# A change to a kernel

A Trainium2 kernel in raw Bass for eight cores. Each change is traced through the code before it is run; then its result is given, and at the end why.

## The inputs

From the reference program:

~~~python
D_MODEL = 1024
BATCH = 8
SEQ = 4096
DEPTH = 1
HEAD_DIM = 64
DIL_PAIRS = ((128, 1), (512, 4), (2048, 16))
DIL_HEADS_PER_GROUP = 4
DIL_HEADS = DIL_HEADS_PER_GROUP * len(DIL_PAIRS)
DIL_WIDTH = DIL_HEADS * HEAD_DIM
DIL_OUT = DIL_HEADS_PER_GROUP * HEAD_DIM
DIL_QBLOCK = 64
NA_HEADS = 8
NA_WIDTH = NA_HEADS * HEAD_DIM
GRID_W = 64
NA_KH_MAX = 8
NA_KW = 16
NA_QC = 16
NA_KC = NA_QC + NA_KW
N_EXPERTS = 16
EC_CAPACITY_FACTOR = 2
EXPERT_FF = 1024
ROPE_THETA = 10000.0
EPS = 1e-6
SPLIT_SIZES = (DIL_WIDTH, DIL_WIDTH, DIL_WIDTH, NA_WIDTH, NA_WIDTH, NA_WIDTH, D_MODEL, D_MODEL)
IN_COLS = sum(SPLIT_SIZES)
SPLIT_POINTS = tuple(sum(SPLIT_SIZES[:i + 1]) for i in range(len(SPLIT_SIZES) - 1))
def setup_inputs(seed: int = 0) -> dict:
    key = jax.random.key(seed)
    ks = jax.random.split(key, 16)
    f32 = jnp.float32
    def nrm(k, shape, scale):
        return jax.random.normal(k, shape, f32) * scale
    def gain(k, shape):
        return 1.0 + 0.05 * jax.random.normal(k, shape, f32)
    L = DEPTH
    return {
        'x': nrm(ks[0], (BATCH, SEQ, D_MODEL), 1.0),
        'norm1_g': gain(ks[1], (L, D_MODEL)),
        'w_in': nrm(ks[2], (L, D_MODEL, IN_COLS), D_MODEL ** -0.5),
        'dil_q_norm_g': gain(ks[3], (L, HEAD_DIM)),
        'dil_k_norm_g': gain(ks[4], (L, HEAD_DIM)),
        'na_q_norm_g': gain(ks[5], (L, HEAD_DIM)),
        'na_k_norm_g': gain(ks[6], (L, HEAD_DIM)),
        'na_rpb': nrm(ks[7], (L, NA_HEADS, 2 * NA_KH_MAX - 1, 2 * NA_KW - 1), 0.1),
        'w_dil_branch': nrm(ks[8], (L, DIL_OUT, D_MODEL), DIL_OUT ** -0.5),
        'w_na_branch': nrm(ks[9], (L, NA_WIDTH, D_MODEL), NA_WIDTH ** -0.5),
        'w_out': nrm(ks[10], (L, D_MODEL, D_MODEL), D_MODEL ** -0.5),
        'norm2_g': gain(ks[11], (L, D_MODEL)),
        'w_router': nrm(ks[12], (L, D_MODEL, N_EXPERTS), D_MODEL ** -0.5),
        'w_gate': nrm(ks[13], (L, N_EXPERTS, D_MODEL, EXPERT_FF), D_MODEL ** -0.5),
        'w_up': nrm(ks[14], (L, N_EXPERTS, D_MODEL, EXPERT_FF), D_MODEL ** -0.5),
        'w_down': nrm(ks[15], (L, N_EXPERTS, EXPERT_FF, D_MODEL), EXPERT_FF ** -0.5),
    }
~~~

## The kernel

This version passes the check below. Parts that the changes do not touch are left out, as marked.

~~~python
import itertools
import numpy as np
from contextlib import ExitStack
import concourse.bass as bass
import concourse.mybir as mybir
from concourse.bass_utils import run_bass_kernel_spmd
F32 = mybir.dt.float32
BF16 = mybir.dt.bfloat16
I32 = mybir.dt.int32
U32 = mybir.dt.uint32
AF = mybir.ActivationFunctionType
ALU = mybir.AluOpType
AX = mybir.AxisListType
S = 4096
D = 1024
# ... lines 16 to 31 left out
NA_ECOLS = _o
C_IDENT, C_BONES, C_RMAT, C_ONES, C_TRIU = 0, 128, 256, 384, 512
# ... lines 34 to 41 left out
def host_consts():
# ... lines 43 to 56 left out
    q2 = np.arange(512)[None, :] % 256
# ... lines 58 to 73 left out
    cosT = np.tile(cos, (4, 1))
    sinT = np.tile(sin, (4, 1))
    negm = np.zeros((128, NA_ECOLS), np.float32)
# ... lines 77 to 100 left out
CW = 256
PRE = [1, 2, 3, 4, 6, 7, 9, 10, 12, 14]
def build_program():
    nc = bass.Bass("TRN2", target_bir_lowering=False)
    def din(name, shape, dt=F32):
        return nc.dram_tensor(name, list(shape), dt, kind="ExternalInput").ap()
    def dscr(name, shape, dt):
        return nc.dram_tensor(name, list(shape), dt, kind="Internal").ap()
# ... lines 109 to 112 left out
    g2_d = din("g2rep", [128, D])
# ... lines 114 to 116 left out
    negm_d = din("negm", [128, NA_ECOLS])
# ... lines 118 to 120 left out
    wo_d = din("w_out", [D, D])
    wr_d = din("w_router", [D, 32])
# ... lines 123 to 127 left out
    sgT_d = dscr("sgT", [2048, S], BF16)
    v_d = dscr("vtok", [S, 1280], BF16)
    h2_d = dscr("h2", [S, D], BF16)
    wcv_d = dscr("wcv", [len(PRE), 3, 128, 8, D], BF16)
    uid = [0]
    def sbuf(es, name, shape, dtype):
        uid[0] += 1
        return es.enter_context(nc.sbuf_tensor("sb%d_%s" % (uid[0], name), list(shape), dtype))
    def psum(es, name, shape, dtype):
        uid[0] += 1
        return es.enter_context(nc.psum_tensor("ps%d_%s" % (uid[0], name), list(shape), dtype))
    def sring(es, name, n, shape, dtype):
        return [sbuf(es, "%s%d" % (name, i), shape, dtype) for i in range(n)]
# ... lines 141 to 146 stand in the diff
            return [sem("%s%d" % (name, i)) for i in range(n)]
        cst = sbuf(es, "cst", [128, C_TOTAL], F32)
        cstb = sbuf(es, "cstb", [128, C_IOTA], BF16)
# ... lines 150 to 154 left out
        ident_b = cstb[:, C_IDENT:C_IDENT + 128]
# ... lines 156 to 172 left out
        N_CONV = 24 * len(PRE)
        conv_at = iter(range(N_CONV))
        def convert_next(e, n):
# ... lines 176 to 206 stand in the diff
        a_ln = sem("a_ln")
        a_rr = sem("a_rr")
        a_xn = sem("a_xn")
# ... lines 210 to 212 left out
        w_ld = sems("w_ld", 4)
        b_mm = sem("b_mm")
        b_vact = sem("b_vact")
        b_vdve = sem("b_vdve")
        b_sig = sem("b_sig")
        b_sq = sem("b_sq")
        b_ms = sem("b_ms")
        b_ln = sem("b_ln")
        b_rstd = sem("b_rstd")
        b_nrm = sem("b_nrm")
        b_rot = sem("b_rot")
        b_t1 = sem("b_t1")
        b_t2 = sem("b_t2")
        b_add = sem("b_add")
        stg_st = sems("stg_st", NSTG)
        vst_st = sems("vst_st", NVST)
        chunks = []
        for (nm, c0, wd) in W_SEGS:
# ... lines 231 to 233 left out
        for tb in range(8):
# ... lines 235 to 237 left out
        NB1 = len(itemsB)
        for ci, (nm, col0, off) in enumerate(chunks):
# ... lines 240 to 249 left out
        NB = len(itemsB)
        first_of = {}
        chunk_end = {}
        for (n, ci, kd, a, b) in itemsB:
            first_of.setdefault(ci, n)
            chunk_end[ci] = n + 1
        nv_act, nv_dve, ng, nq, nd, nst, nvs, npair = {}, {}, {}, {}, {}, {}, {}, {}
        c_va = c_vd = c_g = c_q = c_d = c_vs = c_pair = 0
        c_st = [0] * NSTG
        for (n, ci, kd, a, b) in itemsB:
# ... lines 260 to 266 left out
            if kd == 'g':
                c_g += 1
            if kd in 'nd':
                c_q += 1
            if kd == 'd':
                c_d += 1
            if kd != 'v':
                npair[n] = c_pair
                if b % 2 == 0:
                    c_st[c_pair % NSTG] += 1
                nst[n] = c_st[c_pair % NSTG]
# ... lines 278 to 283 stand in the diff
            return vst[v_slot(n, j) % NVST][:, j % 4, :]
        def v_free(e, n, j):
            k = v_slot(n, j)
            if k > NVST:
                e.wait_ge(vst_st[k % NVST], 16 * ((k - 1) // NVST))
        def stage(n, tb):
            return stg[npair[n] % NSTG][:, (tb % 2) * 512:(tb % 2) * 512 + 512]
        def stg_free(e, n, tb):
            if tb % 2 == 0 and nst[n] > 1:
                e.wait_ge(stg_st[npair[n] % NSTG], 16 * (nst[n] - 1))
        def psA_free(e, n):
            _, ci, kd, a, b = itemsB[n]
            if kd == 'v' and a % 2 == 0:
                e.wait_ge(b_vact, nv_act[n])
            elif kd == 'v':
                e.wait_ge(b_vdve, nv_dve[n])
            elif kd == 'g':
                e.wait_ge(b_sig, ng[n])
            else:
                e.wait_ge(b_nrm, nq[n])
        def load_wchunk(e, ci):
            nm, col0, off = chunks[ci]
            if ci >= 4:
                e.wait_ge(b_mm, chunk_end[ci - 4])
            e.dma_start(out=wbf[ci % 4][:],
                        in_=win_d[:, col0:col0 + CW].rearrange("(c p) n -> p c n", p=128)).then_inc(w_ld[ci % 4], 16)
        def load_x(e, t):
            if t >= 6:
                e.wait_ge(a_xn, t - 5)
            e.dma_start(out=xt[t % 6][:], in_=x_d[t * 128:(t + 1) * 128, :]).then_inc(a_xld[t % 6], 16)
        def A_norm_act(e, t):
# ... lines 315 to 318 left out
            e.activation(out=junk[:], in_=xt[k][:], func=AF.Square, accum_out=ss[k][:]).then_inc(a_ss, 1)
# ... lines 320 to 322 left out
            e.activation(out=ll[k][:], in_=ss[k][:], func=AF.Ln, scale=1.0 / D, bias=EPS).then_inc(a_ln, 1)
# ... lines 324 to 337 left out
        def B_v_sp(e, n, j):
            nm, col0, off = chunks[itemsB[n][1]]
# ... lines 340 to 481 left out
        def B_dve(e):
            e.wait_ge(cs_ld, 32)
            for i in range(NB1, NB + 3):
# ... lines 485 to 488 left out
                if NB1 <= i - 1 < NB:
                    n, ci, kd, j, tb = itemsB[i - 1]
                    if kd in 'nd':
# ... lines 492 to 502 left out
                        if chunks[ci][0] == 'kn':
                            a_ = psA[n % 4][:].rearrange("p (a m j) -> p m a j", a=8, m=4)
                            r_ = rstd[q % 2][:].rearrange("p (a m j) -> p m a j", a=8, m=4)
                            for m in range(4):
                                ins = e.scalar_tensor_tensor(out=dst[:, m * 128:(m + 1) * 128].rearrange("p (a j) -> p a j", j=16),
                                                             in0=a_[:, m], scalar=gcol, in1=r_[:, m], op0=ALU.mult, op1=ALU.mult)
                            ins.then_inc(b_nrm, 1)
                        else:
                            e.scalar_tensor_tensor(out=dst, in0=psA[n % 4][:], scalar=gcol, in1=rstd[q % 2][:],
                                                   op0=ALU.mult, op1=ALU.mult).then_inc(b_nrm, 1)
                if NB1 <= i - 3 < NB:
                    n, ci, kd, j, tb = itemsB[i - 3]
                    if kd == 'd':
# ... lines 516 to 519 left out
                        e.tensor_tensor(out=t2[d % 2][:], in0=rotps[d % 2][:], in1=sinT[:, tb * 512:(tb + 1) * 512],
                                        op=ALU.mult).then_inc(b_t2, 1)
                        e.wait_ge(b_t2, d)
                        e.wait_ge(b_t1, d)
                        stg_free(e, n, tb)
                        e.tensor_tensor(out=stage(n, tb), in0=t1[d % 2][:], in1=t2[d % 2][:], op=ALU.add).then_inc(b_add, 1)
        def B_pool(e):
            e.wait_ge(cs_ld, 32)
            for i in range(NB1, NB + 3):
# ... lines 529 to 532 left out
                if NB1 <= i - 3 < NB:
                    n, ci, kd, j, tb = itemsB[i - 3]
                    if kd == 'd':
                        d = nd[n]
                        e.wait_ge(b_nrm, nq[n])
                        if d > 2:
                            e.wait_ge(b_add, d - 2)
                        e.tensor_tensor(out=t1[d % 2][:], in0=qnb[d % 4][:], in1=cosT[:, tb * 512:(tb + 1) * 512],
                                        op=ALU.mult).then_inc(b_t1, 1)
                    if n % 2 == 0:
                        e.wait_ge(b_mm, n + 1)
                        convert_next(e, 1)
        def B_sp(e):
            for i in range(NB1, NB + 3):
# ... lines 547 to 552 stand in the diff
                        e.wait_ge(b_sig, ng[n])
                        B_store(e, n, sgT_d, SG_ROW[nm] + off + j * 128, tb)
                if NB1 <= i - 1 < NB:
                    n, ci, kd, j, tb = itemsB[i - 1]
                    nm, col0, off = chunks[ci]
                    if kd == 'n' and tb % 2 == 1:
                        e.wait_ge(b_nrm, nq[n])
                        B_store(e, n, qkT_d, QK_ROW[nm] + off + j * 128, tb)
                if NB1 <= i - 3 < NB:
                    n, ci, kd, j, tb = itemsB[i - 3]
                    nm, col0, off = chunks[ci]
                    if kd == 'd' and tb % 2 == 1:
                        e.wait_ge(b_add, nd[n])
                        B_store(e, n, qkT_d, QK_ROW[nm] + off + j * 128, tb)
# ... lines 567 to 590 stand in the diff
        esC.close()
        ones64 = cstb[:, C_ONES:C_ONES + 64]
        qd_ld = sems("qd_ld", 2)
        vg_ld = sems("vg_ld", 2)
        c_s = sem("c_s")
        c_exp = sem("c_exp")
        c_win = sem("c_win")
        c_y = sem("c_y")
        c_d = sem("c_d")
        c_ln = sem("c_ln")
        c_rd = sem("c_rd")
        c_yT = sem("c_yT")
        pairs = [(g, hp) for g in range(3) for hp in range(2)]
        itemsC = [(pi, r, jj) for pi, (g, hp) in enumerate(pairs) for r in range(GD[g]) for jj in range(S // GD[g] // 256)]
        NC_ = len(itemsC)
        end_c = {pi: max(n for n in range(NC_) if itemsC[n][0] == pi) + 1 for pi in range(6)}
        NWIN = 8 * 6
# ... lines 608 to 611 left out
        def c_pieces(n):
# ... lines 613 to 615 left out
            for a in range(2):
                j = 2 * jj + a
                lo, seen, hi = max(0, 128 * j - 64), (128 * j + 64 if j else 0), min(L, 128 * j + 192)
                for f, t in ((lo, seen), (seen, hi)):
                    while f < t:
                        t1 = min(t, (f // 512 + 1) * 512)
# ... lines 622 to 630 left out
        def C_load_V(e, g):
            d = GD[g]
            nblk = S // d // 128
            for r in range(d):
                e.dma_start(out=Vg[g % 2][:, r * nblk:(r + 1) * nblk, :],
                            in_=v_d[:, g * 256:(g + 1) * 256].rearrange("(j p r) c -> r p j c", p=128, r=d)[r]).then_inc(vg_ld[g % 2], 16)
        def C_load_pair(e, pi):
            g, hp = pairs[pi]
            k_ = pi % 2
            row = (4 * g + 2 * hp) * 64
            if pi >= 2:
# ... lines 642 to 651 stand in the diff
            C_load_pair(e, 3)
            e.wait_ge(c_win, 16)
# ... lines 654 to 661 stand in the diff
                    pi, r, jj = itemsC[i]
                    g, hp = pairs[pi]
                    d = GD[g]
                    k_ = pi % 2
                    L = S // d
                    if i == 0 or itemsC[i - 1][0] != pi:
                        e.wait_ge(qd_ld[k_], 32 * (pi // 2 + 1))
                    if i >= 2:
                        e.wait_ge(c_exp, i - 1)
                    sp_ = sps[i % 2]
                    q3 = qD[k_][:].rearrange("p (u r) -> p r u", r=d)
# ... lines 673 to 687 left out
                    ins.then_inc(c_s, 1)
                n = i - 1
                if n >= 0:
                    pi, r, jj = itemsC[n]
                    g, hp = pairs[pi]
# ... lines 693 to 695 left out
                    e.wait_ge(c_exp, n + 1)
                    for k, (a, f, w, win, o) in enumerate(c_pieces(n)):
                        first, last = c_first[win] == (n, k), c_last[win] == (n, k)
                        if first and win >= 2:
                            e.wait_ge(c_y, win - 1)
                            e.wait_ge(c_d, win - 1)
                        for bank, is_den in ((yo[win % 2], False), (do[win % 2], True)):
                            for s_ in range(2):
# ... lines 704 to 706 left out
                                ins = e.matmul(bank[ps_, o:o + w], lhsT=lhsT, rhs=pt[n % 3][:, s_, f:f + w], start=first, stop=last)
                        if last:
                            ins.then_inc(c_win, 1)
# ... lines 710 to 714 left out
            if g == 1:
                return buf.rearrange("p (u r) -> p r u", r=d)[:, w // 2, (w % 2) * 512:(w % 2) * 512 + 512]
            return buf.rearrange("p (u r) -> p r u", r=d)[:, 2 * w:2 * w + 2, :]
# ... lines 718 to 724 stand in the diff
                    f, t = c_cols(i)
                    e.wait_ge(c_s, i + 1)
                    e.activation(out=pt[i % 3][:, :, f:t], in_=sps[i % 2][:, :, f:t], func=AF.Exp, scale=0.125).then_inc(c_exp, 1)
                while nw < NWIN and c_last[nw][0] <= i - 2:
                    if nw >= 32:
                        z = nw - 32
                        e.wait_ge(c_d, nw + 1)
                        if z:
                            e.wait_ge(c_rd, z)
                        e.activation(out=lnd[:], in_=dsum[nw % 2][:], func=AF.Ln).then_inc(c_ln, 1)
                        e.wait_ge(c_ln, z + 1)
                        if z >= 2:
                            e.wait_ge(c_yT, z - 1)
                        e.activation(out=rdC[nw % 2][:], in_=lnd[:], func=AF.Exp, scale=-1.0).then_inc(c_rd, 1)
# ... lines 739 to 744 stand in the diff
                    e.wait_ge(c_win, w + 1)
                    ya, da = c_tokens(yacc[hp][:], w), c_tokens(dacc[hp][:], w)
                    yp, dp = c_like(yo[w % 2][:], w), c_like(do[w % 2][:], w)
                    if g == 0:
                        e.tensor_copy(out=da, in_=dp).then_inc(c_d, 1)
                        e.tensor_copy(out=ya, in_=yp).then_inc(c_y, 1)
                    elif g == 1:
                        e.wait_ge(c_d, 8 * hp + 8)
                        e.wait_ge(c_y, 8 * hp + 8)
                        e.tensor_tensor(out=da, in0=dp, in1=da, op=ALU.add).then_inc(c_d, 1)
                        e.tensor_tensor(out=ya, in0=yp, in1=ya, op=ALU.add).then_inc(c_y, 1)
                    else:
                        e.wait_ge(c_d, 16 + 8 * hp + 8)
                        e.wait_ge(c_y, 16 + 8 * hp + 8)
# ... lines 759 to 761 left out
                        e.tensor_tensor(out=c_like(dsum[w % 2][:], w), in0=dp, in1=da, op=ALU.add).then_inc(c_d, 1)
                        e.tensor_tensor(out=c_like(ysum[w % 2][:], w), in0=yp, in1=ya, op=ALU.add).then_inc(c_y, 1)
                z = w - 1 - 32
                if z >= 0:
                    g, hp = pairs[(w - 1) // 8]
                    e.wait_ge(c_rd, z + 1)
                    e.wait_ge(c_y, w)
# ... lines 769 to 799 stand in the diff
        d_eh = sem("d_eh")
        d_s = sem("d_s")
        d_exp = sem("d_exp")
        d_blk = sem("d_blk")
        d_ln = sem("d_ln")
# ... lines 805 to 812 left out
        def na_high(i):
            return (4, 8, 0) if i == 0 else ((7, 8, 0) if i < 7 else (7, 4, 0))
        def D_load_pair(e, hp):
# ... lines 816 to 847 stand in the diff
            ncol, c0 = NA_NCOL[m], NA_COL0[m]
            if first and blk >= 2:
                e.wait_ge(d_att, blk - 1)
            seen = NA_COL0[m - 1] + NA_NCOL[m - 1] - c0 if fresh and m else 0
            spans = [(0, seen), (seen, ncol)] if seen else [(0, ncol)]
            for is_den in (False, True):
                bank = (db if is_den else yb)[blk % 2]
                for (f, t) in spans:
# ... lines 856 to 868 stand in the diff
                    hp, i, m = G // 32, (G % 32) // 4, G % 4
                    k_ = hp % 2
                    if G % 32 == 0:
                        e.wait_ge(d_eh, 2 * hp + 2)
                        e.wait_ge(q2_ld[k_], 32 * (hp // 2 + 1))
# ... lines 874 to 878 left out
                    q3 = q2[k_][:].rearrange("p (r c) -> p r c", c=64)
# ... lines 880 to 884 left out
                    for s_ in range(2):
                        for hf in range(2):
                            ps_ = slice(64 * hf, 64 * hf + 64)
                            ins = e.matmul(sp_[ps_, s_, 0:w], lhsT=ident8[:, 64 * hf:64 * hf + 64],
                                           rhs=Eh[(2 * hp + s_) % 4][:, vo:vo + w], start=False, stop=True)
                    ins.then_inc(d_s, 1)
                n = G - 5
                if n >= 0:
                    hp, i, m = n // 32, (n % 32) // 4, n % 4
                    D_pv(e, n, na_high(i), hp * 9 + i + 1, fresh=True, first=(m == 0), last=(m == 3 and i == 7))
                n = G - 1
# ... lines 896 to 910 stand in the diff
                    i, m = (G % 32) // 4, G % 4
                    w = NA_NROW[i] * NA_NCOL[m]
                    e.wait_ge(d_s, G + 1)
                    e.activation(out=ptn[G % 6][:, :, 0:w], in_=spn[G % 2][:, :, 0:w], func=AF.Exp, scale=0.125).then_inc(d_exp, 1)
                n = G - 5
                if n >= 0 and n % 4 == 0 and (n % 32) // 4 >= 1:
                    B = (n // 32) * 9 + (n % 32) // 4
# ... lines 918 to 923 stand in the diff
                    if B >= 2:
# ... lines 925 to 932 stand in the diff
                nr = 4 if b in (0, 8) else 8
                t0 = 0 if b == 0 else (8 * b - 4) * 64
                e.wait_ge(d_blk, B + 1)
# ... lines 936 to 940 left out
                e.reciprocal(out=rdn[B % 2][:, 0:256], in_=db[B % 2][:, 0:4, :]).then_inc(d_rd, 1)
                e.wait_ge(d_rd, B + 1)
                if nr == 8:
# ... lines 944 to 975 stand in the diff
        xt2_ld = sems("xt2_ld", 2)
        out_st = sems("out_st", 2)
        h2_st = sems("h2_st", 2)
        e_br = sem("e_br")
        e_m = sem("e_m")
# ... lines 981 to 995 left out
        def tile_at(u, off):
            t = (u - off) // 4
            return t if (u - off) % 4 == 0 and 0 <= t < NT else None
# ... lines 999 to 1008 stand in the diff
                    e.wait_ge(e_h2b, t + 1)
                    e.dma_start(out=h2_d[t * 128:(t + 1) * 128, :], in_=h2b[t % 2][:]).then_inc(h2_st[t % 2], 16)
                t = tile_at(u, 21)
                if t is not None:
                    e.wait_ge(e_x1, 2 * t + 2)
                    e.dma_start(out=out_d[t * 128:(t + 1) * 128, :], in_=x1[t % 2][:]).then_inc(out_st[t % 2], 16)
                t = tile_at(u, 16)
                if t is not None:
                    if t >= 2:
                        e.wait_ge(e_x1, 2 * t - 2)
# ... lines 1019 to 1026 stand in the diff
                    tb, j = q // 16, q % 16
                    ob, hf = j // 2, j % 2
                    e.wait_ge(e_m, 2 * (q + 1))
                    if tb >= 2 and j == 0:
                        e.wait_ge(e_px, 8 * (tb - 1))
                    e.tensor_tensor(out=mT[tb % 2][:, ob, hf * 256:(hf + 1) * 256], in0=m1[q % 2][:], in1=m2[q % 2][:],
                                    op=ALU.add).then_inc(e_mT, 1)
        def E_dve(e):
            e.wait_ge(d_att, NBLK)
            e.wait_ge(wr_ld, 32)
            for u in range(NU):
                t = tile_at(u, 24)
                if t is not None:
                    k_ = t % 3
                    e.wait_ge(e_rs, t + 1)
                    e.reciprocal(out=rr2[k_][:], in_=rs2[k_][:]).then_inc(e_rr, 1)
# ... lines 1043 to 1046 left out
                    e.scalar_tensor_tensor(out=h2f[t % 2][:], in0=x1[t % 2][:], scalar=rr2[k_][:, 0:1], in1=g2r[:],
                                           op0=ALU.mult, op1=ALU.mult).then_inc(e_h2f, 1)
                t = tile_at(u, 21)
                if t is not None:
# ... lines 1051 to 1055 left out
                    for ch in range(2):
                        csl = slice(ch * 512, (ch + 1) * 512)
                        e.wait_ge(e_px, 2 * t + ch + 1)
                        e.tensor_tensor(out=x1[t % 2][:, csl], in0=psX[ch][:], in1=xt2[t % 2][:, csl], op=ALU.add).then_inc(e_x1, 1)
                q = half_at(u, 1)
                if q is not None:
# ... lines 1062 to 1065 left out
                    e.wait_ge(sg_ld[tb % 2], 16 * (tb // 2 + 1))
# ... lines 1067 to 1072 left out
        def E_pe(e):
# ... lines 1074 to 1076 left out
            for u in range(NU):
# ... lines 1078 to 1103 left out
                if t is not None:
                    tb, a = t // 4, t % 4
                    if t == 0:
                        e.wait_ge(wo_ld, 128)
# ... lines 1108 to 1116 left out
                if q is not None:
# ... lines 1118 to 1122 left out
                    if q >= 2:
                        e.wait_ge(e_m, 2 * (q - 1))
                    for c in range(2):
                        e.matmul(bk[:, 0:256], lhsT=PA[:, c, osl], rhs=yAT[:, c, tsl], start=(c == 0), stop=(c == 1))
                    for c in range(4):
                        ins = e.matmul(bk[:, 256:512], lhsT=PB[:, c, osl], rhs=attnT[:, c, tsl], start=(c == 0), stop=(c == 3))
# ... lines 1129 to 1141 stand in the diff
                    e.wait_ge(e_lT, t + 1)
                    if t >= 2:
                        e.wait_ge(e_lg, t - 1)
                    e.copy(out=lS[t % 2][:], in_=lTp[:, 0:128]).then_inc(e_lS, 1)
                t = tile_at(u, 28)
                if t is not None:
                    for hf in range(2):
# ... lines 1149 to 1151 left out
                        e.copy(out=h2T[t % 2][:, hf * 4:hf * 4 + 4, :], in_=tpF[hf][:]).then_inc(e_h2T, 1)
                t = tile_at(u, 26)
                if t is not None:
# ... lines 1155 to 1157 left out
                    e.copy(out=h2b[t % 2][:], in_=h2f[t % 2][:]).then_inc(e_h2b, 1)
                t = tile_at(u, 22)
                if t is not None:
# ... lines 1161 to 1164 left out
                    e.activation(out=junk2[:], in_=x1[t % 2][:], func=AF.Square, accum_out=ss2[k_][:]).then_inc(e_ss, 1)
                    e.wait_ge(e_ss, t + 1)
                    if t >= 3:
# ... lines 1168 to 1174 stand in the diff
                e.wait_ge(out_st[k], 16 * 16)
                e.wait_ge(h2_st[k], 16 * 16)
        esG = ExitStack()
        wgu = sring(esG, "wgu", 4, [128, 8, D], BF16)
        wdn = sring(esG, "wdn", 2, [128, 8, D], BF16)
# ... lines 1180 to 1232 left out
        def F_dve(e):
            nv = [0]
            def step(ins):
# ... lines 1236 to 1621 left out
def kernel(x, norm1_g, w_in, dil_q_norm_g, dil_k_norm_g, na_q_norm_g, na_k_norm_g, na_rpb,
           w_dil_branch, w_na_branch, w_out, norm2_g, w_router, w_gate, w_up, w_down):
    x = np.asarray(x, np.float32)
    consts, cosT, sinT, negm, dri, dci = host_consts()
# ... lines 1626 to 1631 left out
    shared = dict(w_in=f(w_in[0]), g1=g1, gv=gv, g2rep=g2rep, consts=consts, cosT=cosT, sinT=sinT,
                  negm=negm, nabias=nabias, w_dil_branch=f(w_dil_branch[0]), w_na_branch=f(w_na_branch[0]),
# ... lines 1634 to 1644 left out
~~~

## The check

Each version is built for the chip and then run in the instruction-level simulator with its race detector on. The run must end, and the outputs must be finite and agree with the reference within bounds. A version can fail by a data race, a semaphore race, a deadlock, NaN or inf, wrong values, a read of memory that it has not written, or a refusal by the build. The simulator fills memory that was never written with NaN and refuses most reads of bytes that still belong to an earlier tile. The race detector takes semaphore waits and drains, with what follows from them, as order. Queue order serves between TensorE's matmuls and transposes, except in the row-tile case below; on another engine it does not order a compute instruction's write after an earlier compute instruction's read, whatever the distance. It also counts as data races, when nothing orders them, two engines on one PSUM bank and 32-partition quadrant, reads included; two matmuls from different row tiles of one tiling mode into one bank and quadrant; and two Pool instructions in which different Q7 cores both read or both write the same 16 partitions, the cores being counted from each operand's start partition. A wait on an engine's compute instruction covers its earlier compute instructions. Most reads of SBUF or PSUM bytes last written under another tensor's name are refused, padding included.

## Change 1, to the kernel above

~~~diff
--- before.py
+++ after.py
@@ -141,6 +141,13 @@
     def pring(es, name, n, shape, dtype):
         return [psum(es, "%s%d" % (name, i), shape, dtype) for i in range(n)]
     with ExitStack() as es:
+        def place(off, name, shape, dtype):
+            with ExitStack() as t:
+                if off:
+                    sbuf(t, "gap", [128, off // 2], BF16)
+                return sbuf(t, name, shape, dtype)
+        def places(off, step, name, n, shape, dtype):
+            return [place(off + step * i, "%s%d" % (name, i), shape, dtype) for i in range(n)]
         def sem(name):
             return es.enter_context(nc.semaphore(name))
         def sems(name, n):
@@ -176,31 +183,32 @@
             for k in itertools.islice(conv_at, n):
                 convert(e, k)
         NSTG, NVST = 8, 8
+        KB = 1024
+        cosT = place(16 * KB, "cosT", [128, S], F32)
+        sinT = place(48 * KB, "sinT", [128, S], F32)
+        wbf = places(0, 4 * KB, "wbf", 4, [128, 8, CW], BF16)
+        vst = places(32 * KB, 2 * KB, "vst", NVST, [128, 4, CW], BF16)
+        hT = place(64 * KB, "hT", [128, 8, S], BF16)
+        stg = places(128 * KB, 2 * KB, "stg", NSTG, [128, 1024], BF16)
+        xt = places(144 * KB, 4 * KB, "xt", 6, [128, D], F32)
+        xn = places(168 * KB, 2 * KB, "xn", 3, [128, D], BF16)
+        junk = place(174 * KB, "junk", [128, D], BF16)
+        ss = places(176 * KB, 32, "ss", 6, [128, 1], F32)
+        ll = places(176 * KB + 192, 32, "ll", 6, [128, 1], F32)
+        rr = places(176 * KB + 384, 32, "rr", 6, [128, 1], F32)
+        sqb = places(144 * KB, KB, "sqb", 3, [128, 512], BF16)
+        lnb = places(147 * KB, 2 * KB, "lnb", 2, [128, 512], F32)
+        rstd = places(151 * KB, 2 * KB, "rstd", 2, [128, 512], F32)
+        qnb = places(155 * KB, KB, "qnb", 4, [128, 512], BF16)
+        t1 = places(159 * KB, 2 * KB, "t1", 2, [128, 512], F32)
+        t2 = places(163 * KB, 2 * KB, "t2", 2, [128, 512], F32)
         esB = ExitStack()
-        hT = sbuf(esB, "hT", [128, 8, S], BF16)
-        cosT = sbuf(esB, "cosT", [128, S], F32)
-        sinT = sbuf(esB, "sinT", [128, S], F32)
-        wbf = sring(esB, "wbf", 4, [128, 8, CW], BF16)
-        vst = sring(esB, "vst", NVST, [128, 4, CW], BF16)
         psA = pring(esB, "psA", 4, [128, 512], F32)
         esA = ExitStack()
-        xt = sring(esA, "xt", 6, [128, D], F32)
-        junk = sbuf(esA, "junk", [128, D], BF16)
-        ss = sring(esA, "ss", 6, [128, 1], F32)
-        ll = sring(esA, "ll", 6, [128, 1], F32)
-        rr = sring(esA, "rr", 6, [128, 1], F32)
-        xn = sring(esA, "xn", 3, [128, D], BF16)
         tp = pring(esA, "tp", 2, [128, 8, 128], BF16)
         esA.close()
         msps = pring(esB, "msps", 2, [128, 512], F32)
         rotps = pring(esB, "rotps", 2, [128, 512], F32)
-        sqb = sring(esB, "sqb", 3, [128, 512], BF16)
-        lnb = sring(esB, "lnb", 2, [128, 512], F32)
-        rstd = sring(esB, "rstd", 2, [128, 512], F32)
-        qnb = sring(esB, "qnb", 4, [128, 512], BF16)
-        t1 = sring(esB, "t1", 2, [128, 512], F32)
-        t2 = sring(esB, "t2", 2, [128, 512], F32)
-        stg = sring(esB, "stg", NSTG, [128, 1024], BF16)
         esB.close()
         a_xld = sems("a_xld", 6)
         a_ss = sem("a_ss")
@@ -278,6 +286,8 @@
                 if b % 2 == 1:
                     c_pair += 1
             nv_act[n], nv_dve[n], ng[n], nq[n], nd[n], nvs[n] = c_va, c_vd, c_g, c_q, c_d, c_vs
+            if kd == 'd':
+                c_st_d = list(c_st)
         def v_slot(n, j):
             return nvs[n] if j % 4 == 3 else nvs[n] + 1
         def v_stage(n, j):
@@ -547,6 +557,8 @@
                 if i < NB:
                     n, ci, kd, j, tb = itemsB[i]
                     nm, col0, off = chunks[ci]
+                    if nm == 'ga' and off == 0 and n == first_of[ci]:
+                        C_early(e)
                     if kd == 'v' and j % 4 == 3:
                         B_v_sp(e, n, j)
                     elif kd == 'g' and tb % 2 == 1:
@@ -567,24 +579,34 @@
         def B_store(e, n, dst, r0, tb):
             k = npair[n] % NSTG
             e.dma_start(out=dst[r0:r0 + 128, (tb - 1) * 512:(tb + 1) * 512], in_=stg[k][:]).then_inc(stg_st[k], 16)
+        def B_read(e):
+            e.wait_ge(b_sig, c_g)
+            e.wait_ge(b_nrm, c_q)
+            e.wait_ge(b_ln, c_q)
+            e.wait_ge(b_t2, nd[NB - 1])
+            e.wait_ge(b_vact, c_va)
+            e.wait_ge(b_vdve, c_vd)
         def B_done(e):
             for k in range(NSTG):
                 e.wait_ge(stg_st[k], 16 * c_st[k])
             for k in range(NVST):
                 e.wait_ge(vst_st[k], 16 * ((c_vs + NVST - 1 - (k - 1) % NVST) // NVST))
-        esCE = ExitStack()
-        yAT = sbuf(esCE, "yAT", [128, 2, S], BF16)
+        yAT = place(0, "yAT", [128, 2, S], BF16)
+        qD = places(16 * KB, 16 * KB, "qD", 2, [128, S], BF16)
+        kD = places(24 * KB, 16 * KB, "kD", 2, [128, S], BF16)
+        Vg = places(48 * KB, 16 * KB, "Vg", 2, [128, 32, 256], BF16)
+        O_EH = 80 * KB + 8288
+        O_C = O_EH + 2 * 8288
+        yacc = places(O_C, 16 * KB, "yacc", 2, [128, S], F32)
+        dacc = places(O_C + 32 * KB, 16 * KB, "dacc", 2, [128, S], F32)
+        ysum = places(O_C + 64 * KB, 2 * KB, "ysum", 2, [128, 512], F32)
+        dsum = places(O_C + 68 * KB, 2 * KB, "dsum", 2, [128, 512], F32)
+        rdC = places(O_C + 72 * KB, 2 * KB, "rdC", 2, [128, 512], F32)
+        ident8 = place(O_C + 76 * KB, "ident8", [128, 128], BF16)
+        O_PT = O_C + 76 * KB + 256
+        lnd = place(O_PT, "lndC", [128, 512], F32)
+        pt = places(O_PT + 2 * KB, 2 * KB, "pt", 3, [128, 2, 512], BF16)
         esC = ExitStack()
-        qD = sring(esC, "qD", 2, [128, S], BF16)
-        kD = sring(esC, "kD", 2, [128, S], BF16)
-        Vg = sring(esC, "Vg", 2, [128, 32, 256], BF16)
-        yacc = sring(esC, "yacc", 2, [128, S], F32)
-        dacc = sring(esC, "dacc", 2, [128, S], F32)
-        pt = sring(esC, "pt", 3, [128, 2, 512], BF16)
-        ysum = sring(esC, "ysum", 2, [128, 512], F32)
-        dsum = sring(esC, "dsum", 2, [128, 512], F32)
-        lnd = sbuf(esC, "lndC", [128, 512], F32)
-        rdC = sring(esC, "rdC", 2, [128, 512], F32)
         sps = pring(esC, "sps", 2, [128, 2, 512], F32)
         yo = pring(esC, "yo", 2, [128, 512], F32)
         do = pring(esC, "do", 2, [128, 512], F32)
@@ -642,10 +664,17 @@
                 e.wait_ge(c_s, end_c[pi - 2])
             e.dma_start(out=qD[k_][:], in_=qkT_d[row:row + 128, :]).then_inc(qd_ld[k_], 16)
             e.dma_start(out=kD[k_][:], in_=qkT_d[768 + row:768 + row + 128, :]).then_inc(qd_ld[k_], 16)
+        def C_early(e):
+            e.wait_ge(b_t1, nd[NB - 1])
+            e.wait_ge(b_t2, nd[NB - 1])
+            for k in range(NSTG):
+                e.wait_ge(stg_st[k], 16 * c_st_d[k])
+            for k in range(NVST):
+                e.wait_ge(vst_st[k], 16 * ((NB1 // 4 + NVST - 1 - (k - 1) % NVST) // NVST))
+            C_load_pair(e, 0)
+            C_load_V(e, 0)
         def C_sp(e):
             B_done(e)
-            C_load_pair(e, 0)
-            C_load_V(e, 0)
             C_load_pair(e, 1)
             C_load_V(e, 1)
             C_load_pair(e, 2)
@@ -654,8 +683,12 @@
             C_load_V(e, 2)
             C_load_pair(e, 4)
             C_load_pair(e, 5)
+            D_load_V(e, 0)
+            D_load_pair(e, 0)
+            D_load_pair(e, 1)
+            D_load_V(e, 1)
         def C_pe(e):
-            B_done(e)
+            B_read(e)
             e.wait_ge(cstb_rdy, 2)
             for i in range(NC_ + 1):
                 if i < NC_:
@@ -718,7 +751,6 @@
         def c_like(ap, win):
             return ap.rearrange("p (r u) -> p r u", r=2) if pairs[win // 8][0] == 2 else ap
         def C_act(e):
-            B_done(e)
             nw = 0
             for i in range(NC_ + 4):
                 if i < NC_:
@@ -739,6 +771,7 @@
                     nw += 1
         def C_dve(e):
             B_done(e)
+            e.tensor_scalar(out=ident8[:], in0=ident_b, scalar1=8.0, scalar2=None, op0=ALU.mult).then_inc(d_id8, 1)
             for w in range(NWIN + 1):
                 if w < NWIN:
                     g, hp = pairs[w // 8]
@@ -769,31 +802,36 @@
                     e.tensor_tensor(out=c_tokens(yAT[:, hp, :], w - 1), in0=c_like(ysum[(w - 1) % 2][:], w - 1),
                                     in1=c_like(rdC[(w - 1) % 2][:], w - 1), op=ALU.mult).then_inc(c_yT, 1)
         def C_pool(e):
+            e.wait_ge(b_mm, NB)
+            e.dma_start(out=negm[:], in_=negm_d).then_inc(nm_ld, 16)
+            for h in range(2):
+                D_load_bias(e, h)
             for w in range(40):
                 e.wait_ge(c_win, w + 4)
                 convert_next(e, 1)
+                if w == 15:
+                    e.wait_ge(nm_ld, 16)
+                    D_bias(e, 0)
+                    D_bias(e, 1)
         def C_done(e):
             e.wait_ge(c_yT, 16)
-        esDE = ExitStack()
-        attnT = sbuf(esDE, "attnT", [128, 4, S], BF16)
-        PA = sbuf(esDE, "PA", [128, 2, D], BF16)
-        PB = sbuf(esDE, "PB", [128, 4, D], BF16)
+        q2, k2 = qD, kD
+        negm = place(80 * KB, "negm", [128, NA_ECOLS], BF16)
+        Eh = places(O_EH, 8288, "Eh", 4, [128, NA_ECOLS], BF16)
+        O_D = O_EH + 4 * 8288
+        attnT = place(O_D, "attnT", [128, 4, S], BF16)
+        PA = place(O_D + 32 * KB, "PA", [128, 2, D], BF16)
+        PB = place(O_D + 36 * KB, "PB", [128, 4, D], BF16)
+        rdn = places(O_D + 44 * KB, 2 * KB, "rdn", 2, [128, 512], F32)
+        lnb_ = place(O_D + 48 * KB, "lnb_", [128, 256], F32)
+        ptn = places(O_PT, 1888, "ptn", 6, [128, 2, 465], BF16)
         esD = ExitStack()
-        q2 = sring(esD, "q2", 2, [128, S], BF16)
-        k2 = sring(esD, "k2", 2, [128, S], BF16)
-        Vn = sbuf(esD, "Vn", [128, 32, 512], BF16)
-        negm = sbuf(esD, "negm", [128, NA_ECOLS], BF16)
-        Eh = sring(esD, "Eh", 4, [128, NA_ECOLS], BF16)
-        ptn = sring(esD, "ptn", 6, [128, 2, 465], BF16)
-        rdn = sring(esD, "rdn", 2, [128, 512], F32)
-        lnb_ = sbuf(esD, "lnb_", [128, 256], F32)
-        ident8 = sbuf(esD, "ident8", [128, 128], BF16)
         spn = pring(esD, "spn", 2, [128, 2, 512], F32)
         yb = pring(esD, "yb", 2, [128, 8, 64], F32)
         db = pring(esD, "db", 2, [128, 8, 64], F32)
         esD.close()
         nm_ld = sem("nm_ld")
-        vn_ld = sem("vn_ld")
+        vn_ld = sems("vn_ld", 2)
         q2_ld = sems("q2_ld", 2)
         nb_ld = sems("nb_ld", 4)
         d_id8 = sem("d_id8")
@@ -816,32 +854,48 @@
             k_ = hp % 2
             if hp >= 2:
                 e.wait_ge(d_s, 32 * (hp - 1))
+            else:
+                e.wait_ge(c_s, end_c[4 + hp])
             e.dma_start(out=q2[k_][:], in_=qkT_d[1536 + hp * 128:1536 + hp * 128 + 128, :]).then_inc(q2_ld[k_], 16)
             e.dma_start(out=k2[k_][:], in_=qkT_d[2048 + hp * 128:2048 + hp * 128 + 128, :]).then_inc(q2_ld[k_], 16)
+        def D_load_V(e, half):
+            e.wait_ge(c_win, 32 if half == 0 else NWIN)
+            for m in range(4):
+                for a in range(8):
+                    e.dma_start(out=Vg[1 - half][a * 16:(a + 1) * 16, :, :].rearrange("j (i m) c -> j m i c", m=4)[:, m],
+                                in_=v_d[:, 768 + half * 256:768 + half * 256 + 256].rearrange("(i a m j) c -> a m j i c", a=8, m=4, j=16)[a, m]).then_inc(vn_ld[half], 16)
         def D_sp(e):
             C_done(e)
-            for hp in range(4):
-                D_load_pair(e, hp)
+            e.dma_start(out=wr[:], in_=wr_d.rearrange("(c p) e -> p c e", p=128)).then_inc(wr_ld, 16)
+            e.dma_start(out=g2r[:], in_=g2_d).then_inc(wr_ld, 16)
+            D_load_pair(e, 2)
+            D_load_pair(e, 3)
+            for tb in range(2):
+                e.wait_ge(d_s, 32 * (3 + tb))
+                load_gates(e, tb)
         def D_load_bias(e, h):
             if h >= 4:
                 e.wait_ge(d_s, 32 * (h // 2 - 1))
             e.dma_start(out=Eh[h % 4][:], in_=nabias_d[h]).then_inc(nb_ld[h % 4], 16)
+        def D_bias(e, h):
+            e.wait_ge(nb_ld[h % 4], 16 * (h // 4 + 1))
+            e.tensor_tensor(out=Eh[h % 4][:], in0=Eh[h % 4][:], in1=negm[:], op=ALU.add).then_inc(d_eh, 1)
         def D_pool(e):
             C_done(e)
-            e.dma_start(out=negm[:], in_=negm_d).then_inc(nm_ld, 16)
-            for h in range(4):
+            for h in range(2, 4):
                 D_load_bias(e, h)
             e.dma_start(out=PA[:], in_=wa_d.rearrange("(c p) n -> p c n", p=128)).then_inc(br_ld, 16)
             e.dma_start(out=PB[:], in_=wb_d.rearrange("(c p) n -> p c n", p=128)).then_inc(br_ld, 16)
-            e.wait_ge(nm_ld, 16)
-            for h in range(8):
+            for h in range(2, 8):
                 if h >= 4:
                     D_load_bias(e, h)
-                e.wait_ge(nb_ld[h % 4], 16 * (h // 4 + 1))
-                e.tensor_tensor(out=Eh[h % 4][:], in0=Eh[h % 4][:], in1=negm[:], op=ALU.add).then_inc(d_eh, 1)
+                D_bias(e, h)
                 if h >= 3:
                     convert_next(e, 6)
             convert_next(e, N_CONV)
+            e.wait_ge(d_blk, 18)
+            for c in range(8):
+                e.dma_start(out=WO[:, c, :], in_=wo_d[c * 128:(c + 1) * 128, :]).then_inc(wo_ld, 16)
         def D_pv(e, n, part, blk, fresh, first, last):
             hp, i, m = n // 32, (n % 32) // 4, n % 4
             r0, nr, br = part
@@ -856,13 +910,13 @@
                     for s_ in range(2):
                         ps_ = slice(64 * s_, 64 * s_ + 64)
                         h = 2 * hp + s_
-                        lhsT = ones64 if is_den else Vn[:, i * 4 + m, h * 64:(h + 1) * 64]
+                        lhsT = ones64 if is_den else Vg[1 - hp // 2][:, i * 4 + m, (h % 4) * 64:(h % 4 + 1) * 64]
                         p3 = ptn[n % 6][:, s_, r0 * ncol:(r0 + nr) * ncol].rearrange("p (r c) -> p r c", c=ncol)
                         ins = e.matmul(bank[ps_, br:br + nr, c0 + f:c0 + t], lhsT=lhsT, rhs=p3[:, :, f:t], start=first, stop=last and t == ncol)
             if last:
                 ins.then_inc(d_blk, 1)
         def D_pe(e):
-            C_done(e)
+            e.wait_ge(c_exp, NC_)
             e.wait_ge(d_id8, 1)
             for G in range(NGD + 5):
                 if G < NGD:
@@ -896,15 +950,14 @@
                 if 0 <= n < NGD:
                     hp, i, m = n // 32, (n % 32) // 4, n % 4
                     if n == 0:
-                        e.wait_ge(vn_ld, 16 * 32)
+                        e.wait_ge(c_y, NWIN)
+                        e.wait_ge(c_d, NWIN)
+                    if n % 64 == 0:
+                        e.wait_ge(vn_ld[n // 64], 16 * 32)
                     e.wait_ge(d_exp, n + 1)
                     D_pv(e, n, na_low(i), hp * 9 + i, fresh=(i == 0), first=(m == 0 and i == 0), last=(m == 3))
         def D_act(e):
-            C_done(e)
-            for m in range(4):
-                for a in range(8):
-                    e.dma_start(out=Vn[a * 16:(a + 1) * 16, :, :].rearrange("j (i m) c -> j m i c", m=4)[:, m],
-                                in_=v_d[:, 768:1280].rearrange("(i a m j) c -> a m j i c", a=8, m=4, j=16)[a, m]).then_inc(vn_ld, 16)
+            e.wait_ge(c_rd, 16)
             na = 0
             for G in range(NGD + 3):
                 if G < NGD:
@@ -918,6 +971,8 @@
                     e.wait_ge(d_blk, B + 1)
                     if na:
                         e.wait_ge(d_ra, na)
+                    else:
+                        C_done(e)
                     e.activation(out=lnb_[:], in_=db[B % 2][:, 4:8, :], func=AF.Ln).then_inc(d_ln, 1)
                     na += 1
                     e.wait_ge(d_ln, na)
@@ -925,8 +980,6 @@
                         e.wait_ge(d_att, B - 1)
                     e.activation(out=rdn[B % 2][:, 256:512], in_=lnb_[:], func=AF.Exp, scale=-1.0).then_inc(d_ra, 1)
         def D_dve(e):
-            C_done(e)
-            e.tensor_scalar(out=ident8[:], in0=ident_b, scalar1=8.0, scalar2=None, op0=ALU.mult).then_inc(d_id8, 1)
             na = 0
             for B in range(NBLK):
                 hp, b = B // 9, B % 9
@@ -944,32 +997,30 @@
                     e.wait_ge(d_ra, na)
                 e.tensor_tensor(out=attnT[:, hp, t0:t0 + nr * 64], in0=yb[B % 2][:, 0:nr, :].rearrange("p r c -> p (r c)"),
                                 in1=rdn[B % 2][:, 0:nr * 64], op=ALU.mult).then_inc(d_att, 1)
+        wr = place(O_D + 49 * KB, "wr", [128, 8, 32], F32)
+        g2r = place(O_D + 50 * KB, "g2r", [128, D], F32)
+        xt2 = places(O_D + 54 * KB, 4 * KB, "xt2", 2, [128, D], F32)
+        sg = places(16 * KB, 16 * KB, "sg", 2, [128, 16, 512], BF16)
+        mT = places(48 * KB, 8 * KB, "mT", 2, [128, 8, 512], BF16)
+        WO = place(64 * KB, "WO", [128, 8, D], BF16)
+        m1 = places(80 * KB, KB, "m1", 2, [128, 256], F32)
+        m2 = places(82 * KB, KB, "m2", 2, [128, 256], F32)
+        x1 = places(84 * KB, 4 * KB, "x1", 2, [128, D], F32)
+        junk2 = place(92 * KB, "junk2", [128, D], BF16)
+        h2f = places(94 * KB, 4 * KB, "h2f", 2, [128, D], F32)
+        h2b = places(102 * KB, 2 * KB, "h2b", 2, [128, D], BF16)
+        h2T = places(106 * KB, 4 * KB, "h2T", 2, [128, 8, 128], F32)
+        lS = places(114 * KB, KB // 2, "lS", 2, [128, 128], F32)
+        ss2 = places(115 * KB, 32, "ss2", 3, [128, 1], F32)
+        rs2 = places(115 * KB + 96, 32, "rs2", 3, [128, 1], F32)
+        rr2 = places(115 * KB + 192, 32, "rr2", 3, [128, 1], F32)
         esE = ExitStack()
-        WO = sbuf(esE, "WO", [128, 8, D], BF16)
-        wr = sbuf(esE, "wr", [128, 8, 32], F32)
-        g2r = sbuf(esE, "g2r", [128, D], F32)
-        sg = sring(esE, "sg", 2, [128, 16, 512], BF16)
         psE = pring(esE, "psE", 2, [128, 512], F32)
         psX = pring(esE, "psX", 2, [128, 512], F32)
         lgp = psum(esE, "lgp", [128, 512], F32)
         lTp = psum(esE, "lTp", [128, 512], F32)
-        lS = sring(esE, "lS", 2, [128, 128], F32)
-        m1 = sring(esE, "m1", 2, [128, 256], F32)
-        m2 = sring(esE, "m2", 2, [128, 256], F32)
-        mT = sring(esE, "mT", 2, [128, 8, 512], BF16)
-        xt2 = sring(esE, "xt2", 2, [128, D], F32)
-        x1 = sring(esE, "x1", 2, [128, D], F32)
-        junk2 = sbuf(esE, "junk2", [128, D], BF16)
-        ss2 = sring(esE, "ss2", 3, [128, 1], F32)
-        rs2 = sring(esE, "rs2", 3, [128, 1], F32)
-        rr2 = sring(esE, "rr2", 3, [128, 1], F32)
-        h2f = sring(esE, "h2f", 2, [128, D], F32)
-        h2b = sring(esE, "h2b", 2, [128, D], BF16)
         tpF = pring(esE, "tpF", 2, [128, 4, 128], F32)
-        h2T = sring(esE, "h2T", 2, [128, 8, 128], F32)
         esE.close()
-        esDE.close()
-        esCE.close()
         wr_ld = sem("wr_ld")
         wo_ld = sem("wo_ld")
         sg_ld = sems("sg_ld", 2)
@@ -999,10 +1050,13 @@
         def half_at(u, off):
             q = u - off
             return q if 0 <= q < 128 else None
+        def load_gates(e, tb):
+            if tb >= 2:
+                e.wait_ge(e_m, 32 * (tb - 1))
+            e.dma_start(out=sg[tb % 2][:],
+                        in_=sgT_d[:, tb * 512:(tb + 1) * 512].rearrange("(o p) t -> p o t", p=128)).then_inc(sg_ld[tb % 2], 16)
         def E_sp(e):
             e.wait_ge(d_att, NBLK)
-            e.dma_start(out=wr[:], in_=wr_d.rearrange("(c p) e -> p c e", p=128)).then_inc(wr_ld, 16)
-            e.dma_start(out=g2r[:], in_=g2_d).then_inc(wr_ld, 16)
             for u in range(NU):
                 t = tile_at(u, 26)
                 if t is not None:
@@ -1019,8 +1073,6 @@
                     e.dma_start(out=xt2[t % 2][:], in_=x_d[t * 128:(t + 1) * 128, :]).then_inc(xt2_ld[t % 2], 16)
         def E_pool(e):
             e.wait_ge(d_att, NBLK)
-            for c in range(8):
-                e.dma_start(out=WO[:, c, :], in_=wo_d[c * 128:(c + 1) * 128, :]).then_inc(wo_ld, 16)
             for u in range(NU):
                 q = half_at(u, 2)
                 if q is not None:
@@ -1129,13 +1181,6 @@
                     ins.then_inc(e_br, 1)
         def E_act(e):
             e.wait_ge(d_att, NBLK)
-            def load_gates(tb):
-                if tb >= 2:
-                    e.wait_ge(e_m, 32 * (tb - 1))
-                e.dma_start(out=sg[tb % 2][:],
-                            in_=sgT_d[:, tb * 512:(tb + 1) * 512].rearrange("(o p) t -> p o t", p=128)).then_inc(sg_ld[tb % 2], 16)
-            load_gates(0)
-            load_gates(1)
             for u in range(NU):
                 t = tile_at(u, 31)
                 if t is not None:
@@ -1168,7 +1213,7 @@
                         e.wait_ge(e_rr, t - 2)
                     e.activation(out=rs2[k_][:], in_=ss2[k_][:], func=AF.Sqrt, scale=1.0 / D, bias=EPS).then_inc(e_rs, 1)
                 if u % 16 == 2 and 2 <= (u - 2) // 16 + 1 < 8:
-                    load_gates((u - 2) // 16 + 1)
+                    load_gates(e, (u - 2) // 16 + 1)
         def E_done(e):
             e.wait_ge(e_lgc, 1)
             for k in range(2):
~~~

### Trace

1. Hunks in order.
- `place`/`places`: allocate a gap plus a tensor, then release both, so every tensor sits at a chosen offset.
- Phase A and B buffers go to offsets; `c_st_d` records store counts at the last 'd' item.
- `B_sp` calls `C_early` at the first 'ga' item; `B_read` is added for PE.
- C buffers, `ident8` and `lnd` are placed; `C_early` takes pair 0 and V group 0; `C_sp` adds D loads.
- `C_act` loses `B_done`; `C_dve` writes `ident8`; `C_pool` loads `negm` and `Eh[0..1]` and runs two biases.
- `q2,k2 = qD,kD`; `Vn` becomes `Vg`; `vn_ld` becomes two semaphores.
- `D_sp`, `D_pool`, `D_pe`, `D_act`, `D_dve`: moved loads and narrower waits.
- E buffers placed; `wr`, `g2r`, `WO` and gates 0 and 1 load during D.

2. Map in bytes from the common base. `wbf` 0-16K, `cosT` 16-32K, `vst` 32-48K, `sinT` 48-64K, `hT` 64-128K, `stg` 128-144K, `xt` 144-168K; scalars end at 180800. `yAT` 0-16K; `qD0,kD0` 16-32K; `qD1,kD1` 32-48K; `Vg0` 48-64K; `Vg1` 64-80K; `negm` 81920; `Eh0,Eh1` 90208-106784. `O_C`=106784: `yacc` to 139552, `dacc` to 172320, `ysum` to 176416, `dsum` to 180512, `rdC` to 184608, `ident8` to 184864. `O_PT`=184864: `lnd` to 186912, `pt` to 193056; `ptn` ends at 196192. The constants allocated below this base are partly left out, so the total cannot be formed.

3. Do `sqb` through `t2` meet `xt` differently? In the old code `esA` closed and they started at `xt`'s base: 3K, 4K, 4K, 4K, 4K, 4K. The new offsets 144K, 147K, 151K, 155K, 159K, 163K are identical relative to `xt`. Only `stg` moves, to bytes nothing earlier uses.

4. `C_early`: `qD0,kD0` cover `cosT`, `Vg0` covers `sinT`. Readers are Pool's t1 product (`b_t1`) and DVE's t2 product (`b_t2`), both awaited at `nd[NB-1]`, the full count. DRAM rows 0 and 768 come from 'd' stores, awaited at `16 * c_st_d[k]`. Can a later 'n' store meet that count? `stg_free` holds the slot writer until `16*(nst-1)`, so store c+1 is issued only after store c landed. No.
Could SP block on its own stores? A 'd' store is issued three iterations late, so this would hang if 'd' items ended within three of the first 'ga'. `W_SEGS` is left out. The row order (1536 and 2048 for NA q and k) and the input column order suggest the 'n' chunks between, but no printed line proves it. A remaining risk, not a finding.
The V wait counts `NB1 // 4` stores with the slot formula of `B_done`; `v_free` protects those counts likewise. How the phase-A items are built is left out.

5. `C_pe` with `B_read`: `sps` takes the `psA` banks, `yo` `msps`, `do` `rotps`. Readers of `psA`: `b_sig`, `b_nrm` (after squares), `b_vact`, `b_vdve`. `msps`: `b_ln`. `rotps`: `b_t2`. All are awaited at totals, so no bank is written under a reader.

6. `C_act` without `B_done`: `pt` and `lnd` start at 184864, above 180800, so they share nothing with B. `rdC[0]` (180512) touches old `ll`/`rr`, but its first write waits `c_d` 33, and DVE passed `B_done` first. `C_dve` writes `yacc`/`dacc` over B's buffers after `B_done`; each B read feeds a store whose completion is awaited there.

7. `C_pool`: `negm`, `Eh0`, `Eh1` lie in `hT` bytes, read by PE only, and `wait_ge(b_mm, NB)` covers those. `Eh1` ends at 106784, exactly where `yacc` begins. Trip w=15 waits `c_win` 19, then `nm_ld` and `nb_ld` inside `D_bias`; `d_eh` reaches 2, which hp 0 needs. `Eh2`, `Eh3` (106784-123360) load after `C_done`, when `yacc` is dead. A size check: rows 12, 15, 11 by roughly 109 columns give about 4142 columns, 8284 bytes, under 8288; the exact value is left out.

8. `D_load_V(0)` waits `c_win` 32: windows 16-31 are group 1, the users of `Vg1`. `D_load_V(1)` waits 48, the last use of `Vg0` by group 2. Shapes: [16,8,256] on both sides. Each half has 32 DMAs, 512 counts, matching `16 * 32`; n=0 and n=64 wait for them, and low parts precede high parts for a given n. Index `Vg[1 - hp // 2]`, columns `(h % 4) * 64`: hp 1, h=3 reads 192-256 of half 0, correct. `D_load_pair(0)` waits `c_s` `end_c[4]`, pair 1 `end_c[5]`; those are the last S matmuls on each slot.

9. `D_pe` waits `c_exp` NC_ before writing `spn` over `sps`, and `c_y`, `c_d` 48 before `yb`/`db` over `yo`/`do`. Those read counts are complete: one increment per window. `ident8` is gated by `d_id8`.

10. `D_act` writes `ptn` over `lnd` and `pt`. `c_rd` 16 completes the last read of `lnd`; `d_s` G+1 comes after all C matmuls on PE, covering `pt`. `lnb_` (172512) lies in `ysum`: the new `else: C_done(e)` precedes its first write.

11. `D_dve` lost `C_done`, so does DVE write bytes its own late yT operations read? `d_blk` 1 implies `c_y`, `c_d` 48, not the products z=14 and z=15, which read `ysum` and `rdC`. At B=0 DVE writes `rdn[0]` 168416-169440 and `attnT` from 123360, both old `dacc`/`yacc`, finished by 48. At B=1 `rdn[1]` is 170464-172512 and its tail crosses `ysum[0]` at 172320. DVE's unconditional reciprocal writes only columns 0:256, to 171488; the upper half is ACT's, behind `C_done`. For b=8 the block is likewise the first half. The overlap closes on the column split.

12. `D_sp`: `wr` 173536 and `g2r` 174560-178656 cover `ysum`/`dsum`, after `C_done`. Gates: `sg[0]` over `q2/k2` slot 0 at `d_s` 96 (hp 2 done), `sg[1]` at 128. Waits run 32, 64, 96, 128, no cycle. `WO` over `Vg1` waits `d_blk` 18; block 17's last matmul is high(63), after all hp 0 and 1 reads. `wo_ld` still reaches 128.

13. E: `xt2[1]` runs to 186848, over `ident8`, `ptn[0]` and 96 bytes of `ptn[1]`, but loads only after `d_att` NBLK. Other E tensors, apart from `xt2[0]` and those of step 12, end below 123360 and are first written behind the same wait. Casting DMAs stay on Pool; the moved SP ones keep their dtype.

14. No fault is established. The riskiest new access is DVE's write to `rdn` beside `ysum`, closed by the `0:256` slice with ACT's `C_done`. What remains is the unseen segment order behind `C_early`, and the unseen base size. The forecast is a pass.

Verdict before the run: it passes the check (chance of passing: 82 in 100).

### Result

The version passed the check. It also gave the right result on a Trainium2 chip.

## Why change 1 passed

A near version failed with a data race:

~~~text
RaceCondition: Single-core race (core 0)
WRITE(sb219_lnb_) without proper synchronization with prior op READ(sb171_ysum0) which is DVE instruction #674, but this WRITE is only synchronized with DVE instructions through #673.
Prior Instruction I-23541 : DVE TensorTensor out=[dt.bfloat16@sb149_yAT_set+4108:[[8192, 128], [1, 2], [16, 256]]] in=[dt.float32@sb171_ysum0_set:[[512, 128], [1, 512]], dt.float32@sb179_rdC0_set:[[512, 128], [1, 512]]] op=AluOpType.mult  update:S[c_yT]++1
Current Instruction I-19876 : ACT Activation out=[dt.float32@sb219_lnb__set:[[256, 128], [1, 256]]] in=[dt.float32@ps237_db1_set+256:[[512, 128], [1, 256]], 0, 1, 0] func=ActivationFunctionType.Ln  update:S[d_ln]++1
~~~

From that version to this one:

~~~diff
--- before.py
+++ after.py
@@ -972,4 +972,6 @@
                     if na:
                         e.wait_ge(d_ra, na)
+                    else:
+                        C_done(e)
                     e.activation(out=lnb_[:], in_=db[B % 2][:, 4:8, :], func=AF.Ln).then_inc(d_ln, 1)
                     na += 1
~~~

The riskiest spot is ACT's first `lnb_` write. `lnb_` sits at `O_D + 48 * KB` = 172512 to 173536. `ysum0` spans 172320 to 174368, so `lnb_` lies wholly inside it. The last read of `ysum0` is DVE's product with w-1 = 46, z = 14. It is issued after the `c_y` increment that brings that semaphore to 48.

ACT's other waits stop short of that product. `d_blk` brings PE's `c_y` and `c_d` waits of 48, and ACT's own chain reaches only `c_yT` 14; the product makes `c_yT` 15. The added `else: C_done(e)` waits `c_yT` 16 before the first Ln, at G = 9, n = 4, B = 1.

The near version lacks exactly those two lines. Its message names the write to `lnb_` from `db1` (B = 1), with DVE order through #673 but not the `ysum0` read #674. That read's output offset 4108 = 4096 + 12 matches hp 1, window 46. The deciding rule is the check's: waits and drains, with what follows from them, give order, and accesses of two engines to tensors placed on shared bytes, one of them a write, need it. The Trainium skill (Trainium Architecture — The Big Picture) agrees that engines run in parallel and synchronize only through semaphores. The passing version completed in the simulator and on the chip; the near version on a chip: not run.

The trace in hindsight. The forecast was right. Step 10 decided it: `lnb_` lies in `ysum`, closed by `else: C_done(e)`, the line the near version lacks. Step 11 rightly saw that `d_blk` does not cover z=14 and z=15. Step 14 ranked `rdn` beside `ysum` first, while the near run reports `lnb_`.
Step 3's "Only `stg` moves" holds among the buffers from `sqb` to `stg` measured from `xt`, but is false of the layout as a whole: `hT` goes from first place to 64K, and `xn` now precedes `junk`; the offsets from `sqb` to `t2` recount correctly.
Step 4 left the segment order behind `C_early` open and step 2 the unseen base size; the result settles both as harmless. Step 7's "about 4142 columns" was a guess on left-out lines.

To carry over. When buffers of successive phases are placed on the same bytes and a phase-end wait is narrowed, list the last reads that the remaining waits do not reach, and check that the first write to each overlapping byte range waits for them.
